# A change to a kernel

A Trainium2 kernel in raw Bass. Each change is traced through the code before it is run; then its result is given, and at the end why.

## The inputs

From the reference program:

~~~python
D_MODEL = 1024
BATCH = 1
SEQ = 256
DEPTH = 1
MIX_WIDTH = D_MODEL
SGU_GROUPS = 4
SGU_CH = D_MODEL // 8
SGU_WIDTH = SGU_GROUPS * SGU_CH
CHUNK = 128
DIFF_HEADS = 4
DIFF_QK_DIM = D_MODEL // 16
DIFF_V_DIM = 2 * DIFF_QK_DIM
DIFF_QK_WIDTH = DIFF_HEADS * 2 * DIFF_QK_DIM
DIFF_WIDTH = DIFF_HEADS * DIFF_V_DIM
Q_BLOCK = 128
IN_WIDTH = 2 * SGU_WIDTH + 2 * DIFF_QK_WIDTH + DIFF_WIDTH
MEM_LEN = 256
MEM_HEADS = 4
MEM_HEAD_DIM = D_MODEL // MEM_HEADS
MEM_WIDTH = MEM_HEADS * MEM_HEAD_DIM
N_GROUPS = 4
EXPERTS_PER_GROUP = 8
N_EXPERTS = N_GROUPS * EXPERTS_PER_GROUP
TOP_K = 2
D_EXPERT = D_MODEL // 2
EXPERT_BLOCK = 128
RMS_EPS = 1e-6
LN_EPS = 1e-5
DEPTH_2 = 2
N_A_LAYERS = (DEPTH_2 + 1) // 2
N_B_LAYERS = DEPTH_2 - N_A_LAYERS
HEAD_DIM = 64
MEM_WIDTH_2 = MEM_HEADS * HEAD_DIM
PRIMARY_WIDTH = D_MODEL - MEM_WIDTH_2
B_HEADS = PRIMARY_WIDTH // HEAD_DIM
CONV_CH = PRIMARY_WIDTH
CONV_WIDTH = 31
D_FF = 256 * ((8 * D_MODEL // 3 + 255) // 256)
MOBA_BLOCK = 256
def setup_inputs(seed=0):
    out = dict(first_inputs(seed))
    for name, value in second_inputs(seed + 1).items():
        if name != "x":
            out[name + "_2"] = value
    return out
def setup_inputs(seed=0):
    import zlib
    import numpy as np
    out = dict(_drawn_inputs(seed))
    spreads = {}
    factors = {'sgu_ln_b': 4.055,
     'lambda_k1': 4.47,
     'lambda_q2': 4.519,
     'norm_xq': 2.751,
     'norm_mem': 3.775,
     'b_router_group': 18.62,
     'b_router_expert': 7.278,
     'ffn1_norm_g_2': 8.0,
     'mix_norm_g_2': 8.0,
     'mem_norm_g_2': 8.0,
     'mem_q_norm_g_2': 8.0,
     'mem_k_norm_g_2': 8.0,
     'ffn2_norm_g_2': 8.0,
     'a_dw_bias_2': 33.752,
     'a_ln_g_2': 64.0,
     'a_ln_b_2': 64.0,
     'kv_norm_g_2': 36.081,
     'k_norm_g_2': 33.023,
     'b_q_norm_g_2': 40.185}
    for name, (base, spread) in spreads.items():
        noise = np.random.default_rng([zlib.crc32(name.encode()), seed]).standard_normal(out[name].shape)
        drawn = base * np.exp(spread * noise) if base else spread * noise
        out[name] = __import__('jax').numpy.asarray(drawn.astype(out[name].dtype))
    for name, factor in factors.items():
        out[name] = (out[name] * factor).astype(out[name].dtype)
    return out
~~~

## The kernel

This version passes the check below. Parts that the changes do not touch are left out, as marked.

~~~python
from contextlib import ExitStack
import concourse.bass as bass
import numpy as np
from concourse import mybir
P = 128
F32 = mybir.dt.float32
F32R = mybir.dt.float32r
BF16 = mybir.dt.bfloat16
I32 = mybir.dt.int32
U32 = mybir.dt.uint32
ALU = mybir.AluOpType
ACT = mybir.ActivationFunctionType
AX = mybir.AxisListType.X
TOK = 256
TT = TOK // P
D = 1024
KT = D // P
CW = 256
# ... lines 19 to 21 left out
D_FF = 2816
PAIRS = D_FF // CW
# ... lines 24 to 26 left out
EG = 4
MAX_ROUNDS = TOK // SLOTS
RMS_EPS, LN_EPS = 1e-6, 1e-5
LAMBDA_INIT = 0.8 - 0.6
NEG = -1e30
MAGIC = 1.5 * 2.0 ** 23
TWO_PI = (6.28125, 0.0019340515136718750, 1.2556659146e-06)
CAUSAL_W = 384
C_ID, C_ONES, C_BLK, C_ROT, C_LT, C_TRIL, C_ND, C_CAUSAL, C_SLOT, C_GRP, C_THR, C_FREQ, C_END = (
# ... lines 36 to 42 left out
    for half in (0, 64):
# ... lines 44 to 57 left out
    for half in (0, 64):
        c[half:half + 16, C_FREQ] = np.tile(freq, 2)
    return c
G_MIX, G_XQ, G_MEM, G_FFN1, G_MIX2, G_MEM2, G_FFN2, G_KV, G_LNG, G_LNB, G_DWB, G_SGUB, G_A = (
    0, 8, 16, 24, 40, 56, 72, 88, 96, 102, 108, 114, 118)
CONV_TAPS, CONV_TILES = 31, 6
TAP_GROUPS = -(-CONV_TAPS // 4)
DW_ROWS = CONV_TAPS * CONV_TILES
G_DW, G_HEAD = 128, 128 + DW_ROWS
G_END = G_HEAD + 6
HG_MQ, HG_MK, HG_K, HG_Q = 0, 2, 4, 5
# ... lines 69 to 102 left out
def build(nc, ins, consts, out):
# ... lines 104 to 107 left out
    ffn_starts = [starts[f"ffn{i}"] for i in range(4)]
    in_ffn = {c for s in ffn_starts for c in range(s, s + 3 * PAIRS)}
    with ExitStack() as ctx:
        def sb(name, shape, dt=F32):
            return ctx.enter_context(nc.sbuf_tensor(name, shape, dt))
        def sem(name):
            return ctx.enter_context(nc.semaphore(name))
        ps = [ctx.enter_context(nc.psum_tensor(f"bank{i}", [P, 512], F32)) for i in range(8)]
# ... lines 116 to 122 left out
        xn = sb("xn", [P, TT, D])
# ... lines 124 to 128 left out
        cst = sb("cst", [P, C_END])
# ... lines 130 to 133 left out
        subln = sb("subln", [P, P])
# ... lines 135 to 137 left out
        ident = cst[:, C_ID:C_ID + P]
        ones = cst[:, C_ONES:C_ONES + P]
        blk64 = cst[:, C_BLK:C_BLK + P]
        rot = cst[:, C_ROT:C_ROT + P]
        before = cst[:, C_LT:C_LT + P]
# ... lines 143 to 154 left out
        sgu_w, sgu_wt = area(8192, 4, P), area(8704, 4, P)
# ... lines 156 to 163 left out
        f_silu, f_prod = area(2048, 2, TOK), area(2560, 2, TOK)
        k2_t = [area(4096 + 512 * l, 2, TOK) for l in range(2)]
        v2_a = [area(5120 + 512 * l, 2, CW) for l in range(2)]
        kb_t, vb_a = area(6144, 6, TOK), area(7680, 2, 768)
        cos_t, sin_t = area(9216, TOK), area(9472, TOK)
# ... lines 169 to 174 left out
        qb_t = area(0, 6, TOK)
# ... lines 176 to 186 left out
        lamp, lams, lame, neglam = take(2), take(2), take(2), take(1)
# ... lines 188 to 198 left out
        lamv = prob[:, 0, 0:256].rearrange("p (a b) -> p a b", a=4)
        posi = prob_t[:, 0, 0:TOK].bitcast(I32)
# ... lines 201 to 208 stand in the diff
        evac_a, evac_v = sem("evac_a"), sem("evac_v")
        ss_ready, ms_ready, rt_ready, xn_ready = [sem(n) for n in ("ss_ready", "ms_ready", "rt_ready", "xn_ready")]
        tr_done, xhi_ready, xlo_ready = sem("tr_done"), sem("xhi_ready"), sem("xlo_ready")
        s_full, s_bias, nm_ready, e_ready, p_ready, t_done, pt_ready, o_done, o_hi, o_evac = [sem(n) for n in (
            "s_full", "s_bias", "nm_ready", "e_ready", "p_ready", "t_done", "pt_ready", "o_done", "o_hi", "o_evac")]
        sq_ready, hs_done, hms_ready, hrt_ready, hn_ready, rot_done = [sem(n) for n in (
            "sq_ready", "hs_done", "hms_ready", "hrt_ready", "hn_ready", "rot_done")]
        v_link, a_link = sem("v_link"), sem("a_link")
        cols_t, cols_ready, zero_ready = sem("cols_t"), sem("cols_ready"), sem("zero_ready")
        bn_ready, bn_root, wt_done, wt_ready, vn_ready, sp_done, sgu_done = [sem(n) for n in (
            "bn_ready", "bn_root", "wt_done", "wt_ready", "vn_ready", "sp_done", "sgu_done")]
# ... lines 220 to 225 stand in the diff
            csilu_ready, chi_ready, clo_ready = [sem(n) for n in (
                "sig_ready", "conv_ready", "csum_done", "cmu_ready", "cent_ready", "csq_ready", "cms_ready",
                "crt_ready", "cn_ready", "csilu_ready", "chi_ready", "clo_ready")]
        rope_done = sem("rope_done")
        diag_ready, diag_used, tap_done = [sem(n) for n in (
            "diag_ready", "diag_used", "tap_done")]
        wt_copied, o_copied, wr_split, h_added, glu_done = [sem(n) for n in (
            "wt_copied", "o_copied", "wr_split", "h_added", "glu_done")]
        rope_half, rope_sin = sem("rope_half"), sem("rope_sin")
# ... lines 235 to 246 left out
        evac_count, seen = {}, {"a": 0, "v": 0}
# ... lines 248 to 253 left out
        def chunk_source(c):
            a, col, kind = plan[c]
# ... lines 256 to 265 left out
        def stat_cols(u, tt=None):
# ... lines 267 to 275 left out
        def out_bank(head):
            return ps[O_BANK if head < 8 or head // 2 % 2 == 0 else SPARE[int(head >= 12)][1]]
# ... lines 278 to 284 stand in the diff
                    sp.wait_ge(lo_ready, c - RAW + 1)
                sp.dma_start(chunk_slot(c, plan[c][2]), chunk_source(c)).then_inc(raw_in[c % RAW], 16)
            for c in range(moe_at):
                load_chunk(c)
            def load_expert(x, slot, sem_):
                if slot < 4:
                    a = ins["w_gate" if slot < 2 else "w_up"][0].rearrange("e (k p) n -> p e k n", p=P)
                    src = a[:, bass.ds(x, 1), 4 * (slot % 2):4 * (slot % 2) + 4, :]
                    dst = raw[:, slot, :].rearrange("p (o k n) -> p o k n", o=1, k=4)
                else:
                    a = ins["w_down"][0].rearrange("e (k p) n -> p e k n", p=P)
                    src = a[:, bass.ds(x, 1), 2 * (slot - 4):2 * (slot - 4) + 2, :]
                    dst = raw[:, slot, :].rearrange("p (o k n) -> p o k n", o=1, k=2)
# ... lines 298 to 322 left out
            while c < n_chunks:
                load_chunk(c)
                c += 1
                if c - RAW in ffn_first:
                    s = c - RAW
                    gate, up, down = (plan[s + j][0] for j in range(3))
                    with sp.Fori(1, PAIRS // 2) as i:
                        for j in range(RAW):
                            sp.wait_ge(lo_ready, s + 6 * i + (j - RAW + 1))
                            half = j // 3
                            if j % 3 < 2:
                                src = (gate, up)[j % 3].rearrange("(k p) n -> p k n", p=P)[:, :, bass.ds(2 * CW * i + CW * half, CW)]
                            else:
                                src = down.rearrange("(k p) n -> p k n", p=P)[:, bass.ds(4 * i + 2 * half, 2), :]
                            sp.dma_start(chunk_slot(s + j, "cols" if j % 3 < 2 else "rows"), src).then_inc(raw_in[(s + j) % RAW], 16)
                    c = s + 6 * (PAIRS // 2)
            sp.wait_ge(h_ready, 9)
            sp.dma_start(out[0].rearrange("(t p) d -> p t d", p=P), h[:, :, :]).then_inc(out_done, 16)
# ... lines 341 to 371 stand in the diff
            pool.dma_start(ln_gb[:, 1, :], ins["sgu_ln_b"][0].rearrange("g c -> (g c)").partition_broadcast(P)).then_inc(in_sgu, 16)
            for i, name in enumerate(("lambda_q1", "lambda_k1", "lambda_q2", "lambda_k2")):
                pool.dma_start(lamv[:, i, :], ins[name][0].partition_broadcast(P)).then_inc(in_bc, 16)
            pool.dma_start(subln[:, :], ins["diff_subln"][0].partition_broadcast(P)).then_inc(in_bc, 16)
            pool.dma_start(rb[:, 0:4], ins["b_router_group"][0].partition_broadcast(P)).then_inc(in_bc, 16)
            pool.dma_start(rb[:, 4:36], ins["b_router_expert"][0].partition_broadcast(P)).then_inc(in_bc, 16)
            pool.dma_start(posi, ins["positions_2"][0].partition_broadcast(P)).then_inc(in_bc, 16)
            pool.wait_ge(h_ready, 1)
            pool.dma_start(gain_b[:, 0, :], ins["norm_ffn"][0].partition_broadcast(P)).then_inc(in_late, 16)
# ... lines 381 to 386 left out
            for g in range(TAP_GROUPS):
# ... lines 388 to 390 left out
                for t in range(2):
                    first = G_DW + 6 * 4 * g + 4 + t
                    dst = diag[:, 8 * (g % 2):8 * (g % 2) + 8, :].rearrange("p (j t) c -> p j t c", t=2)[:, 0:taps_n, t, :]
# ... lines 394 to 398 left out
        def _(pe):
            n = {"turn": 0, "unit": 0, "head": 0, "out": 0, "hs": 0, "rot": 0}
            def split_product(dst, a_hi, a_lo, b_hi, b_lo, first, last):
                pe.matmul(dst, a_hi, b_hi, start=first, stop=False, skip_group_check=True)
# ... lines 403 to 437 stand in the diff
            def start_linear(c):
                pe.wait_ge(lo_ready, c + 1)
                at = linear.index(c)
                if at >= 4:
                    e, count = evac_count[linear[at - 4]]
                    pe.wait_ge(evac_a if e == "a" else evac_v, count)
            def x_ready():
                pe.wait_ge(xlo_ready, n["turn"])
# ... lines 446 to 477 left out
            pe.wait_ge(in_c, 16)
            pe.wait_ge(in_rows, 16 * 22)
            pe.transpose(ps[5][:, 0:G_A], rows_a[0:G_A, :], ident[0:G_A, 0:G_A])
            pe.transpose(ps[5][:, 128:256], rows_b, ident)
# ... lines 482 to 490 stand in the diff
                linear_rows(c, 0)
            pe.wait_ge(wt_done, 1)
            for g in range(4):
                mm = pe.transpose(ps[4][:, g * P:g * P + P], sgu_w[:, g, :], ident)
# ... lines 495 to 505 left out
            for hd in range(4):
                for i in range(2):
                    half = slice(64 * i, 64 * i + 64)
                    pe.wait_ge(evac_v, evac_count[7][1])
# ... lines 510 to 515 left out
                values([(slice(0, P), slice(0, P), [(pt[:, 0:P], v[:, 0, :])], True, True),
                        (slice(0, P), slice(P, 2 * P), [(pt[:, P:2 * P], v[:, 0, :]), (pt[:, 2 * P:3 * P], v[:, 1, :])],
# ... lines 518 to 526 stand in the diff
                         for tt in range(TT)]
                pe.wait_ge(evac_a, evac_count[22 + head][1])
                scores(parts)
            def full_out(head):
                turn_probs(prob_slot(8 + head), FULL_BLOCKS)
                pt = prob_t[:, (n["head"] - 1) % 2, :].rearrange("p (m q) -> p m q", m=2)
                values([(slice(0, P), slice(j * TOK, j * TOK + TOK),
                         [(v1_a[:, mt, head * 256 + j * P:head * 256 + j * P + P], pt[:, mt, :]) for mt in range(2)],
# ... lines 535 to 543 stand in the diff
            full_scores(1)
            full_out(0)
            linear_cols(25, 1)
# ... lines 547 to 650 left out
            with pe.If(extra > 0):
# ... lines 652 to 654 left out
                with pe.Fori(0, extra) as r:
                    with pe.Fori(0, EXPERTS) as x:
# ... lines 657 to 665 left out
                        mm.then_inc(over["fill"], 1)
# ... lines 667 to 670 left out
                        down(lambda slot: None, over, step)
                        spread_out(0, over, step)
# ... lines 673 to 690 stand in the diff
                    pt = pt.rearrange("p (m q) -> p m q", m=2)
                    values([(half, slice(0, TOK), [(v2_a[layer][:, mt, head * 64:head * 64 + 64], pt[:, mt, :])
# ... lines 693 to 703 left out
            def attend(heads, beside=None):
                first, unit = n["head"], n["unit"]
# ... lines 706 to 724 left out
            def swiglu(q, x):
                s, b = ffn_starts[q], FT * q
                for bank in range(4):
                    pe.matmul(ps[bank][:, :], zeros[:, 0:P], zeros[:, :], start=True, stop=False, skip_group_check=True)
                def gate_or_up(slot, col, last_first):
                    hi = whi[:, slot, :].rearrange("p (k n) -> p k n", k=KT)
# ... lines 731 to 736 stand in the diff
                        if j == 0 and last_first:
                            mm.then_inc(gu0_done, 1)
                    mm.then_inc(chunk_used, 1)
                def pair(i, phase, last):
# ... lines 741 to 749 left out
                    for j in range(2):
                        pe.wait_ge(hlo_ready, 2 * i + (b + j + 1))
                        for tt in range(TT):
                            for half in range(2):
# ... lines 754 to 759 stand in the diff
                pair(PAIRS - 1, s % SPLIT, True)
            turn(xn, (xn_ready, 10))
            turn(xn, (xn_ready, 10))
            x_ready()
            for layer in range(2):
# ... lines 765 to 780 stand in the diff
            def taps_beside(step):
# ... lines 782 to 792 left out
            pe.wait_ge(clo_ready, 1)
# ... lines 794 to 826 stand in the diff
            pe.wait_ge(o_evac, n["out"])
# ... lines 828 to 834 stand in the diff
            n = {"chunk": 0, "norm": 0, "turn": 0, "unit": 0, "head": 0, "ohi": 0, "hs": 0}
            def round_chunk(c):
                act.wait_ge(raw_in[c % RAW], landed(c))
                if c >= SPLIT:
                    act.wait_ge(chunk_used, c - SPLIT + 1)
                act.activation(whi[:, c % SPLIT, :], raw[:, c % RAW, :], ACT.Copy).then_inc(hi_ready, 1)
            def round_to(c):
# ... lines 842 to 853 stand in the diff
                n["norm"] += 1
            def split_turned(x, gain):
                for kp in range(KT // 2):
                    fill = n["turn"]
                    act.wait_ge(tr_done, fill + 1)
                    for kk in range(2):
                        k = 2 * kp + kk
                        ins_ = act.activation(xhi[x][:, k, :], ps[6 + fill % 2][:, kk * TOK:kk * TOK + TOK], ACT.Copy,
                                              scale=1.0 if gain is None else cols[:, gain + k:gain + k + 1])
                    ins_.then_inc(xhi_ready, 1)
                    n["turn"] += 1
# ... lines 865 to 885 left out
            def out_hi(x, k0, tiles, heads):
                act.wait_ge(o_done, heads)
                act.activation(xhi[x][:, k0:k0 + tiles, :], out_bank(heads - 1)[:, 0:tiles * TOK].rearrange("p (a b) -> p a b", a=tiles),
                               ACT.Copy).then_inc(o_hi, 1)
                n["ohi"] += 1
            def bank_rows(c):
# ... lines 892 to 907 stand in the diff
                    used(c)
                    dst = (u_a if c < 2 else v_a)[:, :, (c % 2) * CW:(c % 2) * CW + CW]
                    act.activation(dst, bank_rows(c), ACT.Gelu).then_inc(evac_a, 1)
                if c == 4:
                    act.wait_ge(in_mem, 16)
                    row_stats(mem_a)
# ... lines 914 to 919 stand in the diff
            for hd in range(4):
                for c in (10 + 2 * hd, 11 + 2 * hd):
                    slope = 2.0 ** (-8.0 * (hd + 1) / 4)
                    exps(CAUSAL_W, prob[:, n["unit"] % 2, :], slope, False)
                    round_to(c + 3)
# ... lines 925 to 1050 left out
            for layer in range(2):
# ... lines 1052 to 1054 left out
                round_to(c + 4)
                head_root()
            act.wait_ge(h_ready, 3)
# ... lines 1058 to 1065 stand in the diff
                round_to(c0 + 2 * i + 4)
                used(c0 + 2 * i + 1)
# ... lines 1068 to 1073 left out
            def attend(widths, x, tiles):
                first = n["head"]
# ... lines 1076 to 1099 left out
            round_to(c0 + 14)
            act.wait_ge(h_ready, 5)
# ... lines 1102 to 1120 stand in the diff
                round_to(c0 + i + 4)
                head_squares(c0 + i)
# ... lines 1123 to 1125 left out
            act.wait_ge(h_ready, 8)
# ... lines 1127 to 1130 left out
        def _(dve):
            n = {"chunk": 0, "norm": 0, "turn": 0, "unit": 0, "head": 0, "out": 0, "hs": 0, "rot": 0, "link": 0, "h": 0}
            def link(ins_):
                n["link"] += 1
                ins_.then_inc(v_link, 1)
                dve.wait_ge(v_link, n["link"])
# ... lines 1137 to 1140 left out
            def split_to(c):
                while n["chunk"] < min(c, n_chunks) and not (n["chunk"] == moe_at and not n.get("moe")):
                    split_chunk(n["chunk"])
                    n["chunk"] += 1
# ... lines 1145 to 1151 left out
            def normed_rows(src):
                row_scale()
                for tt in range(TT):
                    dve.tensor_scalar(xn[:, tt, :], src[:, tt, :], rstd[:, tt:tt + 1], None, ALU.mult).then_inc(xn_ready, 1)
            def split_turned(x, gain):
                for kp in range(KT // 2):
                    fill = n["turn"]
                    dve.wait_ge(xhi_ready, fill + 1)
                    for kk in range(2):
                        k = 2 * kp + kk
                        src = ps[6 + fill % 2][:, kk * TOK:kk * TOK + TOK]
                        if gain is None:
                            ins_ = dve.tensor_tensor(xlo[x][:, k, :], src, xhi[x][:, k, :].bitcast(F32), ALU.subtract)
                        else:
                            ins_ = dve.scalar_tensor_tensor(xlo[x][:, k, :], src, cols[:, gain + k:gain + k + 1],
                                                            xhi[x][:, k, :].bitcast(F32), ALU.mult, ALU.subtract)
                    ins_.then_inc(xlo_ready, 1)
                    n["turn"] += 1
# ... lines 1170 to 1227 left out
            def out_lo(x, k0, tiles, head):
                dve.wait_ge(o_hi, n["olo"] + 1)
                dve.tensor_tensor(xlo[x][:, k0:k0 + tiles, :], out_bank(head)[:, 0:tiles * TOK].rearrange("p (a b) -> p a b", a=tiles),
                                  xhi[x][:, k0:k0 + tiles, :].bitcast(F32), ALU.subtract).then_inc(o_evac, 1)
# ... lines 1232 to 1266 stand in the diff
                    copy_out(c, q_t[:, 2 * (c - 4):2 * (c - 4) + 2, :])
                elif 6 <= c < 8:
# ... lines 1269 to 1271 left out
                if c == 4:
                    row_scale()
                    dve.wait_ge(in_mem, 16)
                    for tt in range(TT):
                        dve.tensor_scalar(xn[:, tt, :], mem_a[:, tt, :], rstd[:, tt:tt + 1], None, ALU.mult).then_inc(xn_ready, 1)
                if c == 5:
# ... lines 1278 to 1281 left out
                    link(ins_)
                    for i in range(8):
# ... lines 1284 to 1290 stand in the diff
                        v = v_a[:, i // 4, (i % 4) * P:(i % 4) * P + P]
                        ins_ = dve.tensor_scalar(v, v, bn2[:, 2 * i:2 * i + 1], ors[:, i:i + 1], ALU.subtract, ALU.mult)
                    link(ins_)
                    for j, op in enumerate((ALU.mult, ALU.add)):
# ... lines 1295 to 1512 left out
            def head_norm(c, dst, gain):
                dve.wait_ge(hs_done, n["hs"] + 1)
                dve.tensor_scalar(prob[:, 1, :], ps[7][:, :], 1.0 / 64, RMS_EPS, ALU.mult, ALU.add).then_inc(hms_ready, 1)
                dve.wait_ge(hrt_ready, n["hs"] + 1)
                link(dve.reciprocal(prob[:, 1, :], prob[:, 1, :]))
                link(dve.scalar_tensor_tensor(dst, bank_rows(c), cols[:, G_HEAD + gain:G_HEAD + gain + 1],
                                              prob[:, 1, :].rearrange("p (a b) -> p a b", a=2), ALU.mult, ALU.mult))
                n["hs"] += 1
                dve.tensor_copy(bn2[:, 0:1], rstd[:, 0:1]).then_inc(hn_ready, 1)
                dve.tensor_copy(bn2[:, 2:3], rstd[:, 0:1]).then_inc(evac_v, 1)
            def rope(qk):
                dve.wait_ge(rot_done, n["rot"] + 1)
                half_turned = prob_t[:, 0, :].rearrange("p (a b) -> p a b", a=2)
                for j in range(2):
                    dve.tensor_tensor(half_turned[:, j, :], ps[6][:, j * TOK:j * TOK + TOK], sin_t, ALU.mult)
                    ins_ = dve.tensor_tensor(qk[:, j, :], qk[:, j, :], cos_t, ALU.mult)
                link(ins_)
                dve.tensor_tensor(qk, qk, half_turned, ALU.add).then_inc(rope_done, 1)
                n["rot"] += 1
            def swiglu(q):
# ... lines 1533 to 1542 left out
                with dve.Fori(0, PAIRS // 2) as it:
                    for half in range(2):
                        for j in range(3):
                            c0_ = s + 3 * half + 3 + j
                            dve.wait_ge(hi_ready, 6 * it + (c0_ + 1))
                            dve.tensor_tensor(wlo[:, c0_ % SPLIT, :], raw[:, c0_ % RAW, :],
                                              whi[:, c0_ % SPLIT, :].bitcast(F32), ALU.subtract).then_inc(lo_ready, 1)
# ... lines 1550 to 1552 left out
                n["chunk"] = s + 3 * PAIRS
                cb = s + 3 * (PAIRS - 1)
                split_to(cb + 4)
# ... lines 1556 to 1567 stand in the diff
                split_to(c + 4)
                head_norm(c, k2_t[layer], HG_MK + layer)
                copy_out(c + 1, v2_a[layer])
            normed_rows(h)
# ... lines 1572 to 1646 left out
            normed_rows(h)
            split_turned(0, G_FFN2)
            swiglu(1)
# ... lines 1650 to 1663 stand in the diff
            c0 = ffn_starts[2] + 3 * PAIRS
# ... lines 1665 to 1672 stand in the diff
                split_to(c0 + 7 + j + 1)
                add_to_h(c0 + 4 + j, j)
# ... lines 1675 to 1687 left out
def kernel(**inputs):
# ... lines 1689 to 1691 left out
    arrays, ins = {}, {}
    for name in _INS:
        a = np.ascontiguousarray(inputs[name])
        arrays[f"in_{name}_dram"] = a
        ins[name] = nc.dram_tensor(f"in_{name}_dram", a.shape, mybir.dt.from_np(a.dtype), kind="ExternalInput").ap()
# ... lines 1697 to 1702 left out
~~~

## The check

Each version is built for the chip and then run in the instruction-level simulator with its race detector on. The run must end, and the outputs must be finite and agree with the reference within bounds. A version can fail by a data race, a semaphore race, a deadlock, NaN or inf, wrong values, a read of memory that it has not written, or a refusal by the build. The simulator fills memory that was never written with NaN and refuses most reads of bytes that still belong to an earlier tile.

## Change 1, to the kernel above

~~~diff
--- before.py
+++ after.py
@@ -201,8 +201,9 @@
         rows_a = prob[:, 1, 0:P]
         rows_b = prob[:, 1, P:2 * P]
         rows_c = prob[:, 1, 2 * P:3 * P]
-        in_x, in_c, in_rows, in_bc, in_mem, in_mem2, in_late, in_sgu = [sem(n) for n in (
-            "in_x", "in_consts", "in_rows", "in_broadcast", "in_mem", "in_mem2", "in_late", "in_sgu")]
+        in_x = [sem(f"in_x{tt}") for tt in range(TT)]
+        in_c, in_rows, in_bc, in_mem, in_mem2, in_late, in_sgu = [sem(n) for n in (
+            "in_consts", "in_rows", "in_broadcast", "in_mem", "in_mem2", "in_late", "in_sgu")]
         raw_in = [sem(f"raw_in{i}") for i in range(RAW)]
         hi_ready, lo_ready = sem("hi_ready"), sem("lo_ready")
         chunk_used = sem("chunk_used")
@@ -220,6 +221,7 @@
         lam_ready, lam_exp, o_ss, o_ms, o_rt, mixed_ready = [sem(n) for n in (
             "lam_ready", "lam_exp", "o_ss", "o_ms", "o_rt", "mixed_ready")]
         h_ready = sem("h_ready")
+        ffn_half, h_tile = sem("ffn_half"), sem("h_tile")
         gu0_done, silu_ready, prod_ready, hhi_ready, hlo_ready = [sem(n) for n in (
             "gu0_done", "silu_ready", "prod_ready", "hhi_ready", "hlo_ready")]
         sig_ready, conv_ready, csum_done, cmu_ready, cent_ready, csq_ready, cms_ready, crt_ready, cn_ready, \
@@ -278,7 +280,8 @@
         block = ctx.enter_context(nc.Block())
         @block.sync
         def _(sp):
-            sp.dma_start(h[:, :, :], ins["x"][0].rearrange("(t p) d -> p t d", p=P)).then_inc(in_x, 16)
+            for tt in range(TT):
+                sp.dma_start(h[:, tt, :], ins["x"][0][tt * P:tt * P + P, :]).then_inc(in_x[tt], 16)
             sp.dma_start(cst[:, :], consts).then_inc(in_c, 16)
             def load_chunk(c):
                 if c >= RAW and c != moe_at and not moe_at <= c < moe_at + RAW:
@@ -341,31 +344,6 @@
             sp.wait_ge(out_done, 16)
         @block.gpsimd
         def _(pool):
-            at_row = [0]
-            def rows(dst, r0, src):
-                n = src.shape[0]
-                pool.dma_start(dst[r0:r0 + n, :], src).then_inc(in_rows, 16)
-                at_row[0] += 1
-            for r0, name in ((G_MIX, "norm_mix"), (G_XQ, "norm_xq"), (G_MEM, "norm_mem")):
-                rows(rows_a, r0, ins[name][0].rearrange("(k p) -> k p", p=P))
-            for r0, name in ((G_FFN1, "ffn1_norm_g_2"), (G_MIX2, "mix_norm_g_2"), (G_MEM2, "mem_norm_g_2"),
-                             (G_FFN2, "ffn2_norm_g_2")):
-                rows(rows_a, r0, ins[name].rearrange("l (k p) -> (l k) p", p=P))
-            rows(rows_a, G_KV, ins["kv_norm_g_2"].rearrange("(k p) -> k p", p=P))
-            for r0, name in ((G_LNG, "a_ln_g_2"), (G_LNB, "a_ln_b_2"), (G_DWB, "a_dw_bias_2")):
-                rows(rows_a, r0, ins[name][0].rearrange("(k p) -> k p", p=P))
-            rows(rows_a, G_SGUB, ins["sgu_b"][0])
-            taps = ins["a_dw_kernel_2"][0].rearrange("j o (k p) -> (j o k) p", p=P)
-            rows(rows_b, 0, taps[0:P])
-            rows(rows_c, 0, taps[P:DW_ROWS])
-            for half in (0, 64):
-                for r, (name, n) in ((HG_MQ, ("mem_q_norm_g_2", 2)), (HG_MK, ("mem_k_norm_g_2", 2)),
-                                     (HG_K, ("k_norm_g_2", 1)), (HG_Q, ("b_q_norm_g_2", 1))):
-                    src = ins[name] if name != "k_norm_g_2" else ins[name].rearrange("(o p) -> o p", o=1)
-                    r0 = DW_ROWS - P + r
-                    pool.dma_start(rows_c[r0:r0 + n, half:half + 64], src).then_inc(in_rows, 16)
-                    at_row[0] += 1
-            assert at_row[0] == 22
             pool.dma_start(mem_a, ins["mem"][0].rearrange("(t p) d -> p t d", p=P)).then_inc(in_mem, 16)
             pool.dma_start(sgu_w, ins["sgu_w"][0].rearrange("g t s -> t g s")).then_inc(in_sgu, 16)
             pool.dma_start(ln_gb[:, 0, :], ins["sgu_ln_g"][0].rearrange("g c -> (g c)").partition_broadcast(P)).then_inc(in_sgu, 16)
@@ -403,35 +381,51 @@
                 pe.matmul(dst, a_lo, b_hi, start=False, stop=False, skip_group_check=True)
                 return pe.matmul(dst, a_hi, b_lo, start=False, stop=last, skip_group_check=True)
             def turn(src, gained=True):
-                pe.wait_ge(*gained)
-                for kp in range(KT // 2):
-                    fill = n["turn"]
-                    if fill >= 2:
-                        pe.wait_ge(xlo_ready, fill - 1)
-                    for kk in range(2):
-                        for tt in range(TT):
-                            k = 2 * kp + kk
-                            mm = pe.transpose(ps[6 + fill % 2][:, kk * TOK + tt * P:kk * TOK + tt * P + P],
-                                              src[:, tt, k * P:k * P + P], ident)
-                    mm.then_inc(tr_done, 1)
-                    n["turn"] += 1
-            def linear_rows(c, x):
+                sem_, rows_written = gained
+                first = n["turn"]
+                def tiles(kp, tt):
+                    for k in (2 * kp, 2 * kp + 1):
+                        at_ = (k % 2) * TOK + tt * P
+                        mm = pe.transpose(ps[6 + (first + kp) % 2][:, at_:at_ + P], src[:, tt, k * P:k * P + P], ident)
+                    return mm
+                if rows_written > 1:
+                    pe.wait_ge(sem_, rows_written - 1)
+                else:
+                    pe.wait_ge(sem_, rows_written)
+                for kp in range(2):
+                    if first + kp >= 2:
+                        pe.wait_ge(xlo_ready, first + kp - 1)
+                    tiles(kp, 0)
+                pe.wait_ge(sem_, rows_written)
+                for kp in range(2):
+                    tiles(kp, 1).then_inc(tr_done, 1)
+                for kp in range(2, KT // 2):
+                    pe.wait_ge(xlo_ready, first + kp - 1)
+                    tiles(kp, 0)
+                    tiles(kp, 1).then_inc(tr_done, 1)
+                n["turn"] += KT // 2
+            def x_part(k, fresh):
+                if fresh and k % 2 == 0:
+                    pe.wait_ge(xlo_ready, n["turn"] - KT // 2 + k // 2 + 1)
+            def linear_rows(c, x, fresh=False):
                 bank, s = linear_bank(c), c % SPLIT
                 start_linear(c)
                 hi = whi[:, s, :].rearrange("p (k n) -> p k n", k=KT)
                 lo = wlo[:, s, :].rearrange("p (k n) -> p k n", k=KT)
                 for tt in range(TT):
                     for k in range(KT):
+                        x_part(k, fresh and tt == 0)
                         mm = split_product(bank[:, tt * CW:tt * CW + CW], xhi[x][:, k, tt * P:tt * P + P],
                                            xlo[x][:, k, tt * P:tt * P + P], hi[:, k, :], lo[:, k, :], k == 0, k == KT - 1)
                 mm.then_inc(chunk_used, 1)
-            def linear_cols(c, x):
+            def linear_cols(c, x, fresh=False):
                 bank, s = linear_bank(c), c % SPLIT
                 start_linear(c)
                 hi = whi[:, s, :].rearrange("p (k n) -> p k n", k=KT)
                 lo = wlo[:, s, :].rearrange("p (k n) -> p k n", k=KT)
                 for j in range(2):
                     for k in range(KT):
+                        x_part(k, fresh and j == 0)
                         mm = split_product(bank[:, j * TOK:j * TOK + TOK], hi[:, k, j * P:j * P + P],
                                            lo[:, k, j * P:j * P + P], xhi[x][:, k, :], xlo[x][:, k, :], k == 0, k == KT - 1)
                 mm.then_inc(chunk_used, 1)
@@ -482,9 +476,8 @@
             m = DW_ROWS - P + 6
             pe.transpose(ps[5][:, 256:256 + m], rows_c[0:m, :], ident[0:m, 0:m]).then_inc(cols_t, 1)
             turn(xn, (xn_ready, 2))
-            x_ready()
             for c in range(4):
-                linear_rows(c, 0)
+                linear_rows(c, 0, c == 0)
             for c in range(4, 8):
                 linear_cols(c, 0)
             for c in range(8, 10):
@@ -518,9 +511,8 @@
                          True, True)], hd)
                 n["out"] += 1
             turn(xn, (mixed_ready, 1))
-            x_ready()
             for c in range(18, 22):
-                linear_rows(c, 0)
+                linear_rows(c, 0, c == 18)
             def full_scores(head):
                 parts = [(slice(tt * TOK, tt * TOK + TOK),
                           [(q1_t[:, 2 * head + j, tt * P:tt * P + P], k1_t[:, 2 * head + j, :]) for j in range(2)])
@@ -535,9 +527,8 @@
                          True, True) for j in range(2)], n["head"] - 1)
                 n["out"] += 1
             turn(xn, (xn_ready, 6))
-            x_ready()
             pe.wait_ge(evac_v, evac_count[17][1])
-            linear_cols(22, 1)
+            linear_cols(22, 1, True)
             linear_cols(23, 1)
             full_scores(0)
             linear_cols(24, 1)
@@ -673,18 +664,18 @@
             for b in range(4):
                 mm = pe.matmul(ps[b][:, :], zeros[:, 0:P], zeros[:, :], start=False, stop=True, skip_group_check=True)
             mm.then_inc(moe_done, 1)
-            def head_norm(c, rope):
+            def head_sums():
                 pe.wait_ge(sq_ready, n["hs"] + 1)
                 if n["hs"] >= 1:
                     pe.wait_ge(hms_ready, n["hs"])
                 pe.matmul(ps[7][:, :], blk64, prob[:, 0, :], start=True, stop=True).then_inc(hs_done, 1)
                 n["hs"] += 1
-                if rope is not None:
-                    pe.wait_ge(hn_ready, n["hs"])
-                    if n["rot"] >= 1:
-                        pe.wait_ge(rope_done, n["rot"])
-                    pe.matmul(ps[6][:, :], rot, rope, start=True, stop=True).then_inc(rot_done, 1)
-                    n["rot"] += 1
+            def rotate(heads, norms):
+                pe.wait_ge(hn_ready, norms)
+                if n["rot"] >= 1:
+                    pe.wait_ge(rope_done, n["rot"])
+                pe.matmul(ps[6][:, :], rot, heads, start=True, stop=True).then_inc(rot_done, 1)
+                n["rot"] += 1
             def memory_head(q, layer, head):
                 half = slice(64 * (head % 2), 64 * (head % 2) + 64)
                 def out(hd, pt):
@@ -731,6 +722,7 @@
                     lo = wlo[:, slot, :].rearrange("p (k n) -> p k n", k=KT)
                     for j in range(2):
                         for k in range(KT):
+                            x_part(k, col == 0 and j == 0)
                             mm = split_product(ps[4 + j][:, col:col + TOK], hi[:, k, j * P:j * P + P],
                                                lo[:, k, j * P:j * P + P], xhi[x][:, k, :], xlo[x][:, k, :],
                                                k == 0, k == KT - 1)
@@ -754,6 +746,8 @@
                                 mm = split_product(ps[2 * tt + half][:, :], hh_hi[:, j, tt * P:tt * P + P],
                                                    hh_lo[:, j, tt * P:tt * P + P], hi[:, j, half * 512:half * 512 + 512],
                                                    lo[:, j, half * 512:half * 512 + 512], False, last and j == 1)
+                            if last and j == 1 and tt == 0:
+                                mm.then_inc(ffn_half, 1)
                     mm.then_inc(chunk_used, 1)
                 with pe.Fori(0, PAIRS - 1) as i:
                     pair(i, s % SPLIT, False)
@@ -765,16 +759,14 @@
                 c = moe_at + 2 * layer
                 linear_cols(c, 1 - layer)
                 linear_rows(c + 1, 1 - layer)
-                head_norm(c, None)
+                head_sums()
             turn(xn, (xn_ready, 12))
-            x_ready()
             swiglu(0, 1)
             turn(xn, (xn_ready, 14))
-            x_ready()
             c0 = ffn_starts[0] + 3 * PAIRS
             for c in range(c0, c0 + 7):
-                linear_cols(c, 0)
-            head_norm(c0 + 6, None)
+                linear_cols(c, 0, c == c0)
+            head_sums()
             pe.wait_ge(hn_ready, n["hs"])
             tap_bank = linear_bank(c0 + 7)
             pe.matmul(tap_bank[:, :], zeros[:, 0:P], zeros[:, :], start=True, stop=False, skip_group_check=True)
@@ -794,33 +786,41 @@
             for c in range(c0 + 7, c0 + 11):
                 linear_rows(c, 1)
             turn(xn, (xn_ready, 16))
-            x_ready()
             swiglu(1, 0)
             turn(xn, (xn_ready, 18))
+            c0 = ffn_starts[1] + 3 * PAIRS
+            linear_cols(c0, 1, True)
+            turn(xn, (xn_ready, 18))
+            linear_cols(c0 + 1, 1)
             x_ready()
-            c0 = ffn_starts[1] + 3 * PAIRS
-            linear_cols(c0, 1)
-            for i in range(1, 3):
-                linear_cols(c0 + i, 1)
-                head_norm(c0 + i - 1, kb_t[:, 2 * i - 2:2 * i, :])
+            hs = n["hs"]
+            head_sums()
+            linear_cols(c0 + 2, 1)
+            rotate(kb_t[:, 0:2, :], hs + 1)
+            head_sums()
             linear_rows(c0 + 3, 1)
-            head_norm(c0 + 2, kb_t[:, 4:6, :])
+            rotate(kb_t[:, 2:4, :], hs + 2)
+            head_sums()
             linear_rows(c0 + 4, 1)
+            rotate(kb_t[:, 4:6, :], hs + 3)
             linear_rows(c0 + 5, 1)
-            pe.wait_ge(rope_done, 3)
-            turn(xn, (xn_ready, 18))
-            x_ready()
+            pe.wait_ge(evac_v, evac_count[c0 + 5][1])
             swiglu(2, 0)
             turn(xn, (xn_ready, 20))
+            c0 = ffn_starts[2] + 3 * PAIRS
+            linear_cols(c0, 1, True)
+            linear_cols(c0 + 1, 1)
+            hs = n["hs"]
             x_ready()
-            c0 = ffn_starts[2] + 3 * PAIRS
-            linear_cols(c0, 1)
-            for i in range(1, 3):
-                linear_cols(c0 + i, 1)
-                head_norm(c0 + i - 1, qb_t[:, 2 * i - 2:2 * i, :])
+            head_sums()
+            linear_cols(c0 + 2, 1)
+            rotate(qb_t[:, 0:2, :], hs + 1)
+            head_sums()
             linear_cols(c0 + 3, 1)
-            head_norm(c0 + 2, qb_t[:, 4:6, :])
-            head_norm(c0 + 3, None)
+            rotate(qb_t[:, 2:4, :], hs + 2)
+            head_sums()
+            rotate(qb_t[:, 4:6, :], hs + 3)
+            head_sums()
             pe.wait_ge(rope_done, 6)
             pe.wait_ge(hn_ready, n["hs"])
             attend([causal_head(head) for head in range(12)] + [memory_head(qm_t, 1, head) for head in range(4)])
@@ -828,7 +828,6 @@
             for c in range(c0 + 4, c0 + 8):
                 linear_rows(c, 0)
             turn(xn, (xn_ready, 22))
-            x_ready()
             swiglu(3, 1)
         @block.scalar
         def _(act):
@@ -842,12 +841,14 @@
                 while n["chunk"] < min(c, n_chunks) and not (n["chunk"] == moe_at and not n.get("moe")):
                     round_chunk(n["chunk"])
                     n["chunk"] += 1
-            def row_stats(src, scratch=None):
+            def row_stats(src, ready=None):
                 i = n["norm"]
                 if n["turn"]:
                     act.wait_ge(tr_done, n["turn"])
                 for tt in range(TT):
-                    act.activation(xn[:, tt, :] if scratch is None else scratch[:, tt, :], src[:, tt, :], ACT.Square,
+                    if ready is not None:
+                        act.wait_ge(*ready[tt])
+                    act.activation(xn[:, tt, :], src[:, tt, :], ACT.Square,
                                    accum_out=sumsq[:, tt:tt + 1]).then_inc(ss_ready, 1)
                 act.wait_ge(ms_ready, i + 1)
                 act.activation(root, meansq, ACT.Sqrt).then_inc(rt_ready, 1)
@@ -892,16 +893,36 @@
                 return linear_bank(c)[:, :].rearrange("p (t n) -> p t n", t=2)
             def used(c):
                 act.wait_ge(chunk_used, c + 1)
-            act.wait_ge(lam_ready, 1)
-            act.activation(lame, lams, ACT.Exp).then_inc(lam_exp, 1)
-            act.wait_ge(rope_half, 1)
-            act.activation(sin_t, f_silu[:, 0, :], ACT.Sin).then_inc(rope_sin, 1)
-            act.activation(cos_t, f_silu[:, 0, :], ACT.Sin, scale=0.5).then_inc(rope_sin, 1)
-            act.wait_ge(in_x, 16)
-            row_stats(h)
-            round_to(3)
+            at_row = [0]
+            def rows(dst, r0, src):
+                n = src.shape[0]
+                act.dma_start(dst[r0:r0 + n, :], src).then_inc(in_rows, 16)
+                at_row[0] += 1
+            for r0, name in ((G_MIX, "norm_mix"), (G_XQ, "norm_xq"), (G_MEM, "norm_mem")):
+                rows(rows_a, r0, ins[name][0].rearrange("(k p) -> k p", p=P))
+            for r0, name in ((G_FFN1, "ffn1_norm_g_2"), (G_MIX2, "mix_norm_g_2"), (G_MEM2, "mem_norm_g_2"),
+                             (G_FFN2, "ffn2_norm_g_2")):
+                rows(rows_a, r0, ins[name].rearrange("l (k p) -> (l k) p", p=P))
+            rows(rows_a, G_KV, ins["kv_norm_g_2"].rearrange("(k p) -> k p", p=P))
+            for r0, name in ((G_LNG, "a_ln_g_2"), (G_LNB, "a_ln_b_2"), (G_DWB, "a_dw_bias_2")):
+                rows(rows_a, r0, ins[name][0].rearrange("(k p) -> k p", p=P))
+            rows(rows_a, G_SGUB, ins["sgu_b"][0])
+            taps = ins["a_dw_kernel_2"][0].rearrange("j o (k p) -> (j o k) p", p=P)
+            rows(rows_b, 0, taps[0:P])
+            rows(rows_c, 0, taps[P:DW_ROWS])
+            for half in (0, 64):
+                for r, (name, layers) in ((HG_MQ, ("mem_q_norm_g_2", 2)), (HG_MK, ("mem_k_norm_g_2", 2)),
+                                     (HG_K, ("k_norm_g_2", 1)), (HG_Q, ("b_q_norm_g_2", 1))):
+                    src = ins[name] if name != "k_norm_g_2" else ins[name].rearrange("(o p) -> o p", o=1)
+                    r0 = DW_ROWS - P + r
+                    act.dma_start(rows_c[r0:r0 + layers, half:half + 64], src).then_inc(in_rows, 16)
+                    at_row[0] += 1
+            assert at_row[0] == 22
+            row_stats(h, ((in_x[0], 16), (in_x[1], 16)))
+            round_to(1)
             act.wait_ge(cols_ready, 1)
             split_turned(0, G_MIX)
+            round_to(3)
             for c in range(10):
                 round_to(c + 3)
                 if c < 4:
@@ -914,6 +935,11 @@
                 if c == 6:
                     act.wait_ge(bn_ready, 1)
                     act.activation(ort, oms, ACT.Sqrt).then_inc(bn_root, 1)
+                    act.wait_ge(lam_ready, 1)
+                    act.activation(lame, lams, ACT.Exp).then_inc(lam_exp, 1)
+                    act.wait_ge(rope_half, 1)
+                    act.activation(sin_t, f_silu[:, 0, :], ACT.Sin).then_inc(rope_sin, 1)
+                    act.activation(cos_t, f_silu[:, 0, :], ACT.Sin, scale=0.5).then_inc(rope_sin, 1)
             act.wait_ge(wt_ready, 1)
             act.activation(sgu_wt.rearrange("p a b -> p (a b)"), ps[4][:, :], ACT.Copy).then_inc(wt_copied, 1)
             split_turned(1, G_MEM)
@@ -1058,8 +1084,7 @@
             row_stats(h)
             split_turned(1, G_FFN1)
             swiglu(0)
-            act.wait_ge(h_ready, 4)
-            row_stats(h)
+            row_stats(h, ((h_tile, 1), (h_ready, 4)))
             split_turned(0, G_MIX2)
             c0 = ffn_starts[0] + 3 * PAIRS
             for i in range(3):
@@ -1102,19 +1127,17 @@
             row_stats(h)
             split_turned(0, G_FFN2)
             swiglu(1)
-            act.wait_ge(h_ready, 6)
-            row_stats(h)
+            row_stats(h, ((h_tile, 2), (h_ready, 6)))
             split_turned(1, G_KV)
             c0 = ffn_starts[1] + 3 * PAIRS
+            split_turned(0, G_FFN1 + 8)
             for i in range(3):
                 round_to(c0 + i + 4)
                 head_squares(c0 + i)
                 head_root()
             round_to(c0 + 9)
-            split_turned(0, G_FFN1 + 8)
             swiglu(2)
-            act.wait_ge(h_ready, 7)
-            row_stats(h)
+            row_stats(h, ((h_tile, 3), (h_ready, 7)))
             split_turned(1, G_MIX2 + 8)
             c0 = ffn_starts[2] + 3 * PAIRS
             for i in range(4):
@@ -1232,35 +1255,16 @@
                 n["olo"] += 1
             n["olo"] = 0
             dve.memset(zeros[:, :], 0.0).then_inc(zero_ready, 1)
+            for tt in range(TT):
+                dve.wait_ge(in_x[tt], 16)
+            normed_rows(h)
             dve.wait_ge(cols_t, 1)
             m = DW_ROWS - P + 6
             dve.tensor_copy(cols[:, 0:G_A], ps[5][:, 0:G_A])
             dve.tensor_copy(cols[:, 128:256 + m], ps[5][:, 128:256 + m]).then_inc(cols_ready, 1)
-            dve.wait_ge(in_bc, 16 * 8)
-            link(dve.tensor_tensor(lamv[:, 0:4:2, :], lamv[:, 0:4:2, :], lamv[:, 1:4:2, :], ALU.mult))
-            dve.tensor_reduce(lams, lamv[:, 0:4:2, :], AX, ALU.add).then_inc(lam_ready, 1)
-            ang, turns = f_silu[:, 0, :], f_silu[:, 1, :]
-            link(dve.tensor_copy(ang, posi))
-            link(dve.tensor_scalar(ang, ang, cst[:, C_FREQ:C_FREQ + 1], None, ALU.mult))
-            link(dve.tensor_scalar(turns, ang, float(np.float32(1 / (2 * np.pi))), MAGIC, ALU.mult, ALU.add))
-            link(dve.tensor_scalar(turns, turns, MAGIC, None, ALU.subtract))
-            for part in TWO_PI:
-                link(dve.scalar_tensor_tensor(ang, turns, -part, ang, ALU.mult, ALU.add))
-            dve.tensor_scalar(ang, ang, -3.1415925, 3.1415925, ALU.max, ALU.min).then_inc(rope_half, 1)
-            dve.wait_ge(lam_exp, 1)
-            dve.scalar_tensor_tensor(neglam, lame[:, 1:2], -LAMBDA_INIT, lame[:, 0:1], ALU.add, ALU.subtract)
-            dve.tensor_scalar(subln[:, :], subln[:, :], 1.0 - LAMBDA_INIT, None, ALU.mult)
-            dve.wait_ge(rope_sin, 2)
-            link(dve.tensor_tensor(cos_t, cos_t, cos_t, ALU.mult))
-            dve.tensor_scalar(cos_t, cos_t, -2.0, 1.0, ALU.mult, ALU.add)
-            dve.wait_ge(in_sgu, 48)
-            for g in range(4):
-                ins_ = dve.tensor_tensor(sgu_w[:, g, :], sgu_w[:, g, :], cst[:, C_TRIL:C_TRIL + P], ALU.mult)
-            ins_.then_inc(wt_done, 1)
-            dve.wait_ge(in_x, 16)
-            normed_rows(h)
+            split_to(1)
+            split_turned(0, G_MIX)
             split_to(3)
-            split_turned(0, G_MIX)
             for c in range(10):
                 split_to(c + 3)
                 if 4 <= c < 6:
@@ -1284,7 +1288,29 @@
                         ins_ = dve.bn_aggr(bn2[:, 2 * i:2 * i + 2], bn6[:, 6 * i:6 * i + 6])
                     link(ins_)
                     dve.tensor_scalar(oms, bn2[:, 1:16:2], LN_EPS, None, ALU.add).then_inc(bn_ready, 1)
+                if c == 6:
+                    dve.wait_ge(in_bc, 16 * 8)
+                    link(dve.tensor_tensor(lamv[:, 0:4:2, :], lamv[:, 0:4:2, :], lamv[:, 1:4:2, :], ALU.mult))
+                    dve.tensor_reduce(lams, lamv[:, 0:4:2, :], AX, ALU.add).then_inc(lam_ready, 1)
+                    ang, turns = f_silu[:, 0, :], f_silu[:, 1, :]
+                    link(dve.tensor_copy(ang, posi))
+                    link(dve.tensor_scalar(ang, ang, cst[:, C_FREQ:C_FREQ + 1], None, ALU.mult))
+                    link(dve.tensor_scalar(turns, ang, float(np.float32(1 / (2 * np.pi))), MAGIC, ALU.mult, ALU.add))
+                    link(dve.tensor_scalar(turns, turns, MAGIC, None, ALU.subtract))
+                    for part in TWO_PI:
+                        link(dve.scalar_tensor_tensor(ang, turns, -part, ang, ALU.mult, ALU.add))
+                    dve.tensor_scalar(ang, ang, -3.1415925, 3.1415925, ALU.max, ALU.min).then_inc(rope_half, 1)
                 if c == 7:
+                    dve.wait_ge(lam_exp, 1)
+                    dve.scalar_tensor_tensor(neglam, lame[:, 1:2], -LAMBDA_INIT, lame[:, 0:1], ALU.add, ALU.subtract)
+                    dve.tensor_scalar(subln[:, :], subln[:, :], 1.0 - LAMBDA_INIT, None, ALU.mult)
+                    dve.wait_ge(rope_sin, 2)
+                    link(dve.tensor_tensor(cos_t, cos_t, cos_t, ALU.mult))
+                    dve.tensor_scalar(cos_t, cos_t, -2.0, 1.0, ALU.mult, ALU.add)
+                    dve.wait_ge(in_sgu, 48)
+                    for g in range(4):
+                        ins_ = dve.tensor_tensor(sgu_w[:, g, :], sgu_w[:, g, :], cst[:, C_TRIL:C_TRIL + P], ALU.mult)
+                    ins_.then_inc(wt_done, 1)
                     dve.wait_ge(bn_root, 1)
                     link(dve.reciprocal(ors, ort))
                     for i in range(8):
@@ -1556,12 +1582,15 @@
                 hidden_tile(PAIRS - 1, 0)
                 hidden_tile(PAIRS - 1, 1)
                 split_to(cb + 6)
-                dve.wait_ge(chunk_used, s + 3 * PAIRS)
                 for tt in range(TT):
+                    if tt == 0:
+                        dve.wait_ge(ffn_half, q + 1)
+                    else:
+                        dve.wait_ge(chunk_used, s + 3 * PAIRS)
                     for half in range(2):
                         dst = h[:, tt, half * 512:half * 512 + 512]
                         ins_ = dve.scalar_tensor_tensor(dst, ps[2 * tt + half][:, :], 0.5, dst, ALU.mult, ALU.add)
-                ins_.then_inc(h_ready, 1)
+                    ins_.then_inc(h_tile if tt == 0 else h_ready, 1)
                 dve.wait_ge(h_ready, (4, 6, 7, 9)[q])
             for layer in range(2):
                 c = moe_at + 2 * layer
@@ -1650,14 +1679,17 @@
             normed_rows(h)
             split_turned(1, G_KV)
             c0 = ffn_starts[1] + 3 * PAIRS
+            split_turned(0, G_FFN1 + 8)
             for i in range(3):
                 split_to(c0 + i + 4)
                 head_norm(c0 + i, kb_t[:, 2 * i:2 * i + 2, :], HG_K)
-                rope(kb_t[:, 2 * i:2 * i + 2, :])
+                if i >= 1:
+                    rope(kb_t[:, 2 * i - 2:2 * i, :])
             for i in range(3):
                 split_to(c0 + i + 7)
+                if i == 1:
+                    rope(kb_t[:, 4:6, :])
                 copy_out(c0 + 3 + i, vb_a[:, :, i * CW:i * CW + CW])
-            split_turned(0, G_FFN1 + 8)
             swiglu(2)
             normed_rows(h)
             split_turned(1, G_MIX2 + 8)
@@ -1665,8 +1697,10 @@
             for i in range(3):
                 split_to(c0 + i + 4)
                 head_norm(c0 + i, qb_t[:, 2 * i:2 * i + 2, :], HG_Q)
-                rope(qb_t[:, 2 * i:2 * i + 2, :])
+                if i >= 1:
+                    rope(qb_t[:, 2 * i - 2:2 * i, :])
             split_to(c0 + 7)
+            rope(qb_t[:, 4:6, :])
             head_norm(c0 + 3, qm_t, HG_MQ + 1)
             attend([CAUSAL_W] * 12 + [512] * 4, 0, range(8))
             for j in range(4):
~~~

### Trace

1. The hunks, in diff order.
- `in_x` becomes two semaphores, with one DMA per half of `h`. `ffn_half` and `h_tile` are new.
- The 22 `in_rows` DMAs move from Pool to ACT.
- `turn` transposes row tile 0 early in banks 6 and 7. `x_part` replaces most `x_ready` calls, including inside `swiglu`.
- `head_norm` on PE becomes `head_sums` and `rotate`, which are spread between linears.
- `swiglu` signals `ffn_half`.
- The second turn after FFN 1 moves ahead of the K/V linears that follow the first.
- ACT `row_stats` gains waits per row tile. Lambda and rope work moves to c == 6 and c == 7 on ACT and DVE.
- DVE adds FFN output per row tile, and rope lags the norm by one.

2. Input loads. `h[:, 0, :]` signals `in_x[0]` and `h[:, 1, :]` signals `in_x[1]`, 16 each. ACT waits for each before its Square, and DVE waits for both before `normed_rows(h)`. Each semaphore carries one DMA, so no partial increments mix. This closes.

3. Row DMAs. ACT issues 3 + 4 + 1 + 3 + 1 + 2 + 8 = 22. PE still waits `16 * 22`, the complete total. They are plain fp32 copies without a cast or accumulate, which the Trainium skill (DMA: Bandwidth & Descriptors) allows from ACT. Inside `rows`, `n` is local, and the outer loop's variable is now `layers`, so ACT's counter dictionary survives.

4. Startup cycle check. ACT issues DMAs, then `row_stats`. DVE computes the scale and writes `xn`, then waits `cols_t`, which PE gives after `in_rows`, independently of `xn`. DVE's `split_to(1)` needs `hi_ready` 1, which ACT gives with `round_to(1)` before waiting `cols_ready`. Both then split turned data, and PE's chunk 0 needs only `lo_ready` 1. Chunks 1 and 2 follow with `round_to(3)` and `split_to(3)`. No cycle.

5. `turn`, first trip: `first` = 0. PE waits `xn_ready` 1 and writes tile 0 into banks 6 and 7, then waits 2 and writes tile 1 with `tr_done` 1 and 2. Fill 2 waits `xlo_ready` 1, and fill 3 waits 2. At `first` = 4, fills 4 and 5 wait 3 and 4, and fills 6 and 7 wait 5 and 6. The general value is fill - 1, exactly the release of that bank. While ACT reads bank 6, PE finishes bank 7. With `mixed_ready` 1 the else branch waits the full count. No bank is touched by two engines at once.

6. Could `fresh` read an unfinished x part? After the first turn n is 4. k = 0 waits 1, k = 2 waits 2, k = 4 waits 3, k = 6 waits 4. DVE subtracts after `xhi_ready`, so `xlo_ready` covers both parts. Row linears check during tt = 0 and column linears during j = 0; both sweep all k, so later passes are covered. In `swiglu` the check is at `col == 0 and j == 0`, and its constant waits are harmless in later loop trips. The call order lies in left-out lines.

7. Zero matmuls in `swiglu` no longer follow `x_ready`. Does a reader of banks 0 to 3 remain? For q = 0, 1 and 3, `turn` waits for `xn` written by DVE after its last reads of those banks: `head_norm` and `copy_out` for q = 0, the previous additions to `h` for q = 1 and 3. For q = 2 the line `pe.wait_ge(evac_v, evac_count[c0 + 5][1])` closes: DVE's in-order queue has evacuated c0 to c0+5 and finished rope 3, since `rope(kb_t[:, 4:6, :])` precedes `copy_out(c0 + 4)`.

8. FFN finish. On the last pair, j = 1, tt = 0, half = 1 increments `ffn_half`. Matmuls complete in program order, so banks 0 and 1 are final. In `swiglu(3, 1)` DVE can read them while PE writes 2 and 3. Then `chunk_used` gates banks 2 and 3. `h_tile` reaches 1, 2, 3 after q = 0, 1, 2, matching ACT's waits; `h_ready` still rises once per FFN. ACT reads `h[:, 0]` while DVE writes `h[:, 1]`, disjoint bytes. ACT's scratch write to `xn` still waits `tr_done`.

9. The moved turn. PE runs turn, linear c0, turn, linear c0+1. `swiglu` leaves chunks through c0+2 split (`split_to(cb + 6)`), so neither linear waits for the later `split_to(c0 + 4)`. ACT and DVE both take `split_turned(1)` then `split_turned(0)`, matching PE. x[0] was last read by FFN 1, already finished. `x_ready()` precedes `head_sums`, so banks 6 and 7 are drained before bank 7 is reused.

10. Rotations by hand for K. PE: sums 0, linear c0+2, rotate 0, sums 1, linear c0+3, rotate 1, sums 2, linear c0+4, rotate 2. DVE: norm 0, norm 1, rope 0, norm 2, rope 1, copy, rope 2. Rotate 1 needs `hn_ready` hs+2 and `rope_done` 1; DVE reaches rope 0 after norm 1, whose sums PE has already issued. Rotate 2 needs norm 3 and `rope_done` 2, also reachable. Linear c0+4 needs the evacuation of c0, given by norm 0, and the split from `split_to(c0 + 5)`. Each reader gets complete values and no cycle appears.

11. For Q, rotate 1 needs `rope_done` 4 and rotate 2 needs 5; DVE gives them as rope 0 and rope 1. Sums 3 follows rotate 2, and DVE does rope 2 before norm 3. PE waits `rope_done` 6 before attention.

12. Deferred lambda and rope. ACT at c == 6 waits `lam_ready` and `rope_half`, given by DVE at c == 6. DVE at c == 7 waits `lam_exp` and `rope_sin` 2, which ACT reaches before any need of c == 7. DVE's `split_to(10)` needs `round_to(10)`, which follows. PE's `wt_done` wait stands after linears 8 and 9, whose splits come before it. `lamv` and `posi` are read before attention writes `prob` or `prob_t`, because ACT passes both waits before its own attention writes, and DVE passes `lam_exp` and `rope_sin` at c == 7 before its own.

13. Does `f_silu`, `area(2048, 2, TOK)`, share floats 2048 to 2559 with a live tensor at c == 6? `q_t`, `u_a` and `v_a` already hold data then. Their definitions are left out, so this stays open. The printed `sgu_w` at 8192 and `cos_t` at 9216 do not overlap it.

14. No printed line yields a fault. The riskiest new access is the `f_silu` write at c == 6, which no printed line settles; the riskiest printed one is DVE's early read of banks 0 and 1, closed by `ffn_half`. The forecast is a pass, with wrong values from the unseen overlap as the main alternative.

Verdict before the run: it passes the check (chance of passing: 70 in 100).

### Result

The version passed the check.

## Why change 1 passed

A near version failed with a data race:

~~~text
PsumBankConflict: PSUM bank conflict (core 0): PE WRITE(bank0) and the earlier DVE READ(bank0) both use PSUM bank 0, partitions 0-31, and nothing orders them: the earlier instruction is DVE instruction #1028 and engine PE is only synchronized with DVE instructions through #1026.
Prior Instruction I-8848 : DVE TensorCopy wait:S[chunk_used]>=115 out=[dt.float32@arena_set+7680:[[9728, 128], [768, 2], [1, 256]]] in=[dt.float32@bank0_set:[[512, 128], [1, 512]]]  update:S[evac_v]++1
[cut]
~~~

From that version to this one:

~~~diff
--- before.py
+++ after.py
@@ -805,4 +805,5 @@
             rotate(kb_t[:, 4:6, :], hs + 3)
             linear_rows(c0 + 5, 1)
+            pe.wait_ge(evac_v, evac_count[c0 + 5][1])
             swiglu(2, 0)
             turn(xn, (xn_ready, 20))
~~~

The place most exposed is the start of `swiglu(2, 0)`, whose first matmuls zero banks 0 to 3. Before the change, `pe.wait_ge(rope_done, 3)`, a turn and `x_ready()` stood there. DVE ran `split_turned(0, G_FFN1 + 8)` after all the copies into `vb_a`, so that wait covered them. The change moves that split ahead of the norms, and the old cover is gone.

What replaces it is `pe.wait_ge(evac_v, evac_count[c0 + 5][1])`, the last copy on DVE's in-order queue. The near version lacks exactly this line. Its message names a DVE TensorCopy waiting `chunk_used` >= 115, writing at offset 7680 with row 768: `vb_a`, first 256 columns, so `copy_out(c0 + 3, ...)`. PE was synchronized only through #1026, against #1028. PE's last earlier waits reach rope 1 (`rope_done` 2, before rotate 2). Linear c0+5 waits only for its split and for the bank of c0+1. The writer is likely the zero matmul on `ps[0]`, since the message gives only PE and bank 0.

The deciding rule, in the message and in the Trainium skill (PSUM — Partial Sum Buffer), is that two engines may not use one bank and quadrant at once. The simulator pass shows the order there; a chip run was not run.

The trace in hindsight. Step 7 decided it: it asked who still reads banks 0 to 3 and closed q = 2 with the very line the near version lacks. One slip is in step 10: "Rotate 2 needs norm 3". In that step's own count the norms are 0, 1 and 2, and `hn_ready` at hs + 3 is given by norm 2; the order stands. Step 14 ranked "DVE's early read of banks 0 and 1" as the riskiest printed access; the near run shows the bank reuse before `swiglu(2, 0)` was at least as exposed. Steps 6 and 13 rested on left-out lines; the pass settles, in the simulator, the `swiglu` call order and the `f_silu` placement.

To carry over. When a change moves a split or turn earlier, check which PSUM evacuations its completion wait also covered, and find the wait that now orders them before the next writer of those banks.
